# A change to a kernel

A Trainium2 kernel in raw Bass. Each change is traced through the code before it is run; then its result is given, and at the end why.

## The inputs

From the reference program:

~~~python
D_MODEL = 1024
BATCH = 1
SEQ = 128
DEPTH = 2
DEC_BATCH = 1
DEC_SEQ = 256
PAST_LEN = 128
F32 = jnp.float32
GRID_W = 64
BLOCK = 128
ROPE_BASE = 10000.0
NEG = -1e30
LN_EPS = 1e-5
RMS_EPS = 1e-6
HY_W = 256
HY_BANDS = 16
HY_EMB = 1 + 2 * HY_BANDS
HY_FFN = 64
HY_SIN_FREQ = 1.0
HY_FAST_DECAY = 0.3
HY_SLOW_DECAY = 1.5
HY_TARGET = 1e-2
WIN_HEADS = 4
WIN_KV_HEADS = 2
WIN_HD = 64
WINDOW = 128
RET_HEADS = 4
RET_DK = 64
RET_DV = 128
MLA_HEADS = 4
MLA_Q_LORA = 256
MLA_KV_LORA = 128
MLA_NOPE = 64
MLA_ROPE = 32
MLA_V = 64
N_EXPERTS = 16
N_GROUPS = 4
TOP_K = 2
D_EXPERT = 256
ROUTE_SCALE = 2.5
N_BRANCH = 4
ALPHA = (2.0 * DEPTH) ** 0.25
BETA = (8.0 * DEPTH) ** -0.25
COL_SIZES = (3 * HY_W,
             WIN_HEADS * WIN_HD, WIN_KV_HEADS * WIN_HD, WIN_KV_HEADS * WIN_HD,
             RET_HEADS * RET_DK, RET_HEADS * RET_DK, RET_HEADS * RET_DV, RET_HEADS * RET_DV,
             MLA_Q_LORA, MLA_KV_LORA, MLA_ROPE,
             N_BRANCH * D_MODEL)
~~~

The reference program's inputs, by name, type and shape:

~~~text
x_prompt: float32 [1, 128, 1024]
x_sample: float32 [1, 256, 1024]
cache_win_k: float32 [1, 2, 128, 2, 64]
cache_win_v: float32 [1, 2, 128, 2, 64]
cache_mla_ckv: float32 [1, 2, 128, 128]
cache_mla_krope: float32 [1, 2, 128, 32]
state_ret_fwd: float32 [1, 2, 4, 64, 128]
state_ret_bwd: float32 [1, 2, 4, 64, 128]
c: float32 [1, 1024]
c_ctx: float32 [1024]
w_ada: float32 [2, 1024, 6144]
b_ada: float32 [2, 6144]
w_in: float32 [2, 1024, 7328]
hy_conv_w: float32 [2, 3, 768]
hy_conv_b: float32 [2, 768]
hy_w1: float32 [2, 33, 64]
hy_b1: float32 [2, 64]
hy_w2: float32 [2, 64, 64]
hy_b2: float32 [2, 64]
hy_w3: float32 [2, 64, 1024]
hy_bias: float32 [2, 2, 256]
win_sink: float32 [2, 4]
ret_decay_fwd: float32 [2, 4]
ret_decay_bwd: float32 [2, 4]
mla_q_norm: float32 [2, 256]
mla_kv_norm: float32 [2, 128]
mla_w_uq: float32 [2, 256, 384]
mla_w_ukv: float32 [2, 128, 512]
w_br_a: float32 [2, 256, 1024]
w_br_b: float32 [2, 256, 1024]
w_br_c: float32 [2, 512, 1024]
w_br_d: float32 [2, 256, 1024]
w_out: float32 [2, 1024, 1024]
ln1_g: float32 [2, 1024]
ln1_b: float32 [2, 1024]
ln2_g: float32 [2, 1024]
ln2_b: float32 [2, 1024]
router_w: float32 [1024, 16]
router_b: float32 [16]
moe_w_gate: float32 [2, 16, 1024, 256]
moe_w_up: float32 [2, 16, 1024, 256]
moe_w_down: float32 [2, 16, 256, 1024]
~~~

## The kernel

This version passes the check below. Parts that the changes do not touch are left out, as marked.

~~~python
import math
from contextlib import ExitStack
import numpy as np
import concourse.bass as bass
from concourse import mybir
F32 = mybir.dt.float32
F32R = mybir.dt.float32r
BF16 = mybir.dt.bfloat16
ALU = mybir.AluOpType
ACT = mybir.ActivationFunctionType
AX = mybir.AxisListType
P = 128
D = 1024
DT = D // P
DEPTH = 2
LP, LS = 128, 256
TOK = LP + LS
NT = TOK // P
GRID_W = 64
SEG = ((0, LP), (LP, TOK))
HYC = 256
BANDS, HY_FFN = 16, 64
HY_EMB = 1 + 2 * BANDS
HEADS = 4
WIN_HD = 64
NOPE, ROPE, MV = 64, 32, 64
QK = NOPE + ROPE
DV = 128
N_EXPERTS, N_GROUPS, D_EXPERT = 16, 4, 256
EPG = N_EXPERTS // N_GROUPS
ROUTE_SCALE = 2.5
ALPHA = (2.0 * DEPTH) ** 0.25
LN_EPS, RMS_EPS = 1e-5, 1e-6
NEG = -1e30
TWO_PI_A = 6.28125
TWO_PI_B = 2.0 * math.pi - TWO_PI_A
ROUND = 1.5 * 2.0 ** 23
PI_BELOW = 3.1415925
SLOTS = 6
MIX_SLOTS = 4
SPLIT_SLOTS = 3
OUT_HELD = 4
BANKS = 8
ADA_UNITS = 4
ADA_BLOCKS = 6 * D // (ADA_UNITS * P)
ADA_FIRST = 2 * D // (ADA_UNITS * P)
FT = 3
GROUP = 32
GROUPS = P // GROUP
def reader(unit):
    if unit.startswith("ada"):
        n = int(unit[3:])
        return f"a{n // ADA_UNITS}" if n % ADA_UNITS == ADA_UNITS - 1 else None
    if unit.startswith("out"):
        return f"out{NT - 1}1" if unit == f"out{DT - 1}" else None
    if unit.startswith("br"):
        return unit[:3] + "3"
    if unit[:2] in ("rv", "rg", "cq", "ck"):
        n = int(unit[2])
        return None if n % 2 == 0 else unit[:2] + (str(n // 2) if unit[0] == "r" else "") + str(NT - 1)
    if unit == "krope":
        return "krp"
    if unit[0] == "g" and unit[1:].isdigit():
        return "gate" + unit[1:]
    return unit
def gate(d, b):
    return (f"gate{d}{b}", [f"g{d}{b}"], [f"gate{d}{b}"])
def ada(n):
    return (f"a{n}", [f"ada{ADA_UNITS * n + i}" for i in range(ADA_UNITS)], [f"a{n}"])
def mod(n):
    return (f"m{n}", [], [f"m{n}"])
def stages():
    s = [ada(0), ada(1), ada(2), ada(3), mod(0), mod(1), mod(2), mod(3),
         ("hT", [], [f"hT{d}" for d in range(DT)]),
         ("fil1", [], ["fil1"]),
         ("hy", [f"hy{i}" for i in range(6)], [f"hy{i}" for i in range(6)]),
         ("fil2", [], ["fil2"]),
         ("rk", ["rk0", "rk1"], ["rk0", "rk1"]),
         ("rq", ["rq0", "rq1"], ["rq0", "rq1"]),
         ("fil3", [], [f"fil3{t}{o}" for t in range(FT) for o in range(2)]),
         ("vT", [], [f"vT{t}" for t in range(NT)]),
         ("rv0", ["rv0", "rv1"], [f"rv0{t}" for t in range(NT)]),
# ... lines 83 to 87 left out
         ("rg1", ["rg2", "rg3"], [f"rg1{t}" for t in range(NT)]),
         ("uT", [], [f"uT{t}" for t in range(NT)]),
         ("wq", ["wq0", "wq1"], ["wq0", "wq1"]),
         ("wk", ["wk"], ["wk"]),
         ("U1", [], [f"U1{f}" for f in range(FT)])]
    for h in range(HEADS):
        s += [(f"ra{h}", [], [f"ra{h}a", f"ra{h}b"])]
        s += [gate(0, h)]
        s += [(f"ro{h}", [], [f"ro{h}"])]
    s += [("yu", [], ["yu0", "yu1"]),
          ("kr", [], ["kr"]),
          ("qkrot", [], ["pq", "pk"]),
          ("kBo", [], ["kBo"]),
          ada(4),
          ("cq", ["cq0", "cq1"], [f"cq{t}" for t in range(NT)]),
          mod(4),
          ("ck", ["ck0", "ck1"], [f"ck{t}" for t in range(NT)]),
          ("krp", ["krope"], ["krp"]),
          ("rs", [], ["rsf", "rsb"])]
    for t in range(NT):
        s += [(f"sB{t}", [], [f"sB{t}{h}" for h in range(HEADS)])]
        if t == 1:
            s += [("dT", [], ["cqT0", "cqT1", "ckT", "krO"])]
        s += [[gate(1, 0)], [gate(1, 1), gate(1, 2)], [gate(1, 3), gate(2, 0)]][t] + [ada(5 + t)]
        s += [(f"pB{t}", [], [f"pB{t}{h}" for h in range(HEADS)]), mod(5 + t), (f"oB{t}", [], [f"oB{t}"])]
    s += [("qD", [], [f"qD{h}" for h in range(HEADS)]),
          ("rK", [], ["rK"]),
          ("kD", [], [f"kD{h}" for h in range(HEADS)]),
          ("vD", [], ["vD0", "vD1"]),
          ("rD", [], ["rD0", "rD1"]),
          ada(8), mod(8)]
    for t in range(NT):
        s += [(f"sD{t}", [], [f"sD{t}{h}" for h in range(HEADS)])]
        s += [[gate(2, 1), gate(2, 2)], [gate(2, 3), gate(3, 0)], [gate(3, 1), gate(3, 2)]][t] + [ada(9 + t)]
        s += [(f"pD{t}", [], [f"pD{t}{h}" for h in range(HEADS)]), mod(9 + t), (f"oD{t}", [], [f"oD{t}"])]
    s += [gate(3, 3),
          ("ycT", [], [f"ycT{k}" for k in range(4)]),
          ]
    for d in range(DT):
        if d >= 4:
            s += [gate(d, b) for b in range(4)]
        s += [(f"br{d}", [f"br{d}a", f"br{d}b"], [f"br{d}{b}" for b in range(4)])]
    s += [("g1", [], [f"g1{c}{h}" for c in range(2) for h in range(2)]),
          ("out", [f"out{k}" for k in range(DT)], [f"out{t}{h}" for t in range(NT) for h in range(2)]),
          ("g2", [], [f"g2{c}{h}" for c in range(2) for h in range(2)]),
          ("h2T", [], [f"h2T{d}" for d in range(DT)]),
          ("rt", [], ["rt"]),
# ... lines 135 to 137 left out
UNITS = [u for _, us, _ in stages() for u in us]
JOBS = [j for _, _, js in stages() for j in js]
UNIT_AT = {u: i for i, u in enumerate(UNITS)}
UNITS_BEFORE = [len(UNITS[s::MIX_SLOTS]) if s < MIX_SLOTS else 0 for s in range(SLOTS)]
UNITS_LAYER = [n + N_EXPERTS for n in UNITS_BEFORE]
MOE_SLOT = [(MIX_SLOTS + j) % SLOTS for j in range(SLOTS)]
IN_UNITS = ([f"hy{i}" for i in range(6)] + ["rk0", "rk1", "rq0", "rq1"] + [f"rv{i}" for i in range(4)]
            + [f"rg{i}" for i in range(4)] + ["wq0", "wq1", "wk", "cq0", "cq1", "ck0", "ck1", "krope"]
            + [f"g{d}{b}" for d in range(DT) for b in range(4)])
SPLIT_UNITS = [u for u in UNITS if u in IN_UNITS]
HALF_UNITS = [u for u in SPLIT_UNITS if reader(u) is None]
ITEMS = [i for n, us, _ in stages() if us for i in ([n] if n[0] == "a" else us)]
SPLIT_AHEAD = {ITEMS[i - 1]: u for i, u in enumerate(ITEMS) if u in SPLIT_UNITS and i and u != SPLIT_UNITS[0]}
SUM_JOBS = [f"sum{t}{h}" for t in range(NT) for h in range(2)]
JOB_AT = {j: i for i, j in enumerate(JOBS)}
JOBS_BEFORE = [len(JOBS[b::BANKS]) for b in range(BANKS)]
assert JOB_AT["cbT"] % BANKS > 1
GATE_BANK, UP_BANK, SUM_BANK = 0, 1, 2
JOBS_LAYER = [n + (2 * N_EXPERTS if b < SUM_BANK else 1) for b, n in enumerate(JOBS_BEFORE)]
JOB_AT |= {j: BANKS * JOBS_BEFORE[SUM_BANK + n] + SUM_BANK + n for n, j in enumerate(SUM_JOBS)}
PARTS = [("conv_w", 18), ("conv_b", 6), ("hy_bias", 4), ("hy_b1", 1), ("hy_b2", 1), ("hy_w1", HY_FFN),
         ("hy_w2", HY_FFN), ("decay", 12), ("q_norm", 2), ("b_ada", 48), ("sink", HEADS), ("kv_norm", 128),
         ("s0f", 2 * DV), ("s0b", 2 * DV), ("ctx_k", LP), ("ctx_v", 2 * WIN_HD), ("ctx_ckv", LP), ("ctx_kr", LP),
         ("w_uq", 2 * HEADS * QK), ("w_ukv", HEADS * (NOPE + MV))]
PART_AT = {}
_at = 0
for _n, _w in PARTS:
    PART_AT[_n] = (_at, _w)
    _at += _w
N_PARAM = _at
CONSTS = [("fwd_s", 2 * 2 * LS), ("fwd_p", 2 * LP), ("inv_s", 2 * 2 * LS), ("inv_p", 2 * LP), ("zT", TOK),
# ... lines 169 to 171 left out
CONST_AT = {}
_at = 0
for _n, _w in CONSTS:
    CONST_AT[_n] = (_at, _w)
    _at += _w
N_CONST = _at
def shape_constants():
    c = {}
    def dft(L):
        w = np.pi * (np.arange(L) + 0.5) / L
        a = np.arange(L)[:, None] * w[None, :]
        return np.cos(a), np.sin(a)
    def by_tile(a):
        return a.reshape(-1, P, a.shape[1]).transpose(1, 0, 2)
# ... lines 186 to 205 left out
    def swap(n, half):
        m = np.zeros((n, n))
        for i in range(n):
            j = i + half if (i // half) % 2 == 0 else i - half
            m[j, i] = 1.0
        return m
    def rope(rot):
        nf = rot // 4
        inv = np.float32(10000.0) ** (-np.arange(nf, dtype=np.float32) / nf)
        row = np.repeat(np.arange(LS // GRID_W, dtype=np.float32), GRID_W)
        col = np.tile(np.arange(GRID_W, dtype=np.float32), LS // GRID_W)
        ang = np.concatenate([row[:, None] * inv, col[:, None] * inv], -1)
        co, si = np.cos(ang).T, np.sin(ang).T
        return np.concatenate([co, co], 0), np.concatenate([-si, si], 0)
# ... lines 220 to 224 left out
    c["cos_b"], c["sin_b"] = np.tile(cb, (2, 1)), np.tile(sb, (2, 1))
# ... lines 226 to 237 left out
    for n, w in (("row_sel", 2), ("expert_sel", N_EXPERTS)):
        c[n] = np.tile(np.eye(GROUP)[:, :w], (GROUPS, 1))
    block = np.concatenate([np.asarray(c[n], np.float32).reshape(P, w) for n, w in CONSTS], 1)
# ... lines 241 to 243 left out
def build(nc, x_in, cond, units_ada, units_in, units_br, units_out, units_moe, params, hy_w3, ln_rows, router_w,
          router_b, consts, dist, hy_decay, y_prompt, y_sample, new_k, new_v, new_ckv, new_krope, new_rf, new_rb):
    x_dram = nc.dram_tensor("x_of_layer", [P, NT, D], F32, kind="Internal").ap()
    comb_dram = nc.dram_tensor("combine_rows", [N_EXPERTS, TOK], F32, kind="Internal").ap()
    with ExitStack() as ctx:
        def sb(name, shape):
            return ctx.enter_context(nc.sbuf_tensor(name, shape, F32))
        def raw_sem(name):
            return ctx.enter_context(nc.semaphore(name))
        psum = ctx.enter_context(nc.psum_tensor("psum", [P, BANKS, 512], F32))
# ... lines 254 to 256 left out
        X = sb("X", [P, NT, D])
        hT_at = nc.sbuf_base
        sb("hT", [P, DT, TOK])
# ... lines 260 to 267 left out
        R1 = sb("R1", [P, 10752])
        GR = sb("GR", [P, 6144])
        RE = sb("RE", [P, 3328])
# ... lines 271 to 293 left out
        def split(name, *shape):
            t = nc.alloc_sbuf_tensor_at(name, [P, *shape], F32R, offset=split_at[0])
            split_at[0] += 4 * int(np.prod(shape))
            assert split_at[0] <= mixers_end
            return t
# ... lines 299 to 307 left out
        def region(t, at, *shape):
            n = int(np.prod(shape))
            v = t[:, at:at + n]
            if len(shape) == 2:
                return v.rearrange("p (a b) -> p a b", a=shape[0])
            if len(shape) == 3:
                return v.rearrange("p (a b c) -> p a b c", a=shape[0], b=shape[1])
            return v
        def part(name):
            a, w = PART_AT[name]
            return prm[:, a:a + w]
        def const(name):
            a, w = CONST_AT[name]
            return cst[:, a:a + w]
        Kc, Ks = region(R1, 0, FT, 512), region(R1, 1536, FT, 512)
        zc = region(R1, 3072, 6, TOK)
        U = region(R1, 5376, FT, 2, HYC)
# ... lines 325 to 334 left out
        qD = region(R1, 2784, HEADS, TOK)
        kD = region(R1, 4320, HEADS, 512)
# ... lines 337 to 351 left out
        E = region(RE, 0, HEADS, 4, P)
        AT = region(RE, 2048, 2, 640)
        dst = region(RE, 2048, 6, P)
        S = region(RE, 0, HEADS, TOK)
        PT = region(RE, 1536, HEADS, TOK)
# ... lines 357 to 360 left out
        ycT = rv[:, :, :].rearrange("p a b -> p (a b)")[:, 0:4 * TOK].rearrange("p (a b) -> p a b", a=4)
        ident = const("ident")
        uq = part("w_uq").rearrange("p (a b) -> p a b", a=2)
        ukv = part("w_ukv").rearrange("p (a b) -> p a b", a=HEADS)
        comb = region(R1, 7680, NT, N_EXPERTS)
        combT = region(R1, 7680 + 64, TOK)
        scores = region(R1, 7680 + 512, NT * N_GROUPS, EPG)
        kout = region(R1, 9216, P)
        fc = region(RE, TOK, TOK)
        sqj = region(RE, 2048, 256)
        upd = region(RE, 0, 2, 512)
        mod_rows = ([region(R1, 512 * n, 512) for n in range(ADA_FIRST)]
                    + [region(R1, 9472 + 512 * (n % 2), 512) for n in range(ADA_FIRST, ADA_BLOCKS)])
        rows = region(R1, 7680 + 1024, 640)
        rt_rows = region(R1, 9472, TOK)
        comb_rows = comb_dram.rearrange("(a b) (c n) -> a b c n", b=2, c=1)
        slot_loaded = [raw_sem(f"slot_loaded{s}") for s in range(SLOTS)]
        layer_free = raw_sem("layer_free")
        filled = [raw_sem(f"bank_filled{b}") for b in range(BANKS)]
        drained = [raw_sem(f"bank_drained{b}") for b in range(BANKS)]
        zeros = ctx.enter_context(nc.sbuf_tensor("zeros", [P, 512], BF16))
        per_layer = {}
        def sem(name, increments):
            s = raw_sem(name)
            per_layer[name] = increments
            return s
        def nth(l, s, k):
            return l * per_layer[s.name] + k
# ... lines 389 to 465 left out
        def settle(eng):
            eng.sem_inc(settled, 1)
        def bank(job):
            return JOB_AT[job] % BANKS
        def filling(l, job):
            return l * JOBS_LAYER[bank(job)] + JOB_AT[job] // BANKS + 2
        def draining(l, job):
            return l * JOBS_LAYER[bank(job)] + JOB_AT[job] // BANKS + 1
        def slot_of(unit):
            return UNIT_AT[unit] % MIX_SLOTS
        def loading(l, unit):
            s = slot_of(unit)
            return l * (16 * UNITS_LAYER[s]) + 16 * (UNIT_AT[unit] // MIX_SLOTS + 1)
        def wait_read(eng, l, u):
            if (job := reader(u)) is not None:
                eng.wait_ge(filled[bank(job)], filling(l, job))
                psum[:, bank(job), :]
            elif u.startswith("ada"):
                n = int(u[3:])
                eng.wait_ge(ada_used, nth(l, ada_used, (ADA_UNITS - 1) * (n // ADA_UNITS) + n % ADA_UNITS + 1))
            elif u in HALF_UNITS:
                eng.wait_ge(half_used, nth(l, half_used, HALF_UNITS.index(u) + 1))
            else:
                eng.wait_ge(out_used, nth(l, out_used, int(u[3:]) + 1))
        block = ctx.enter_context(nc.Block())
        @block.sync
        def _(sp):
# ... lines 493 to 497 left out
            def source(l, u):
                if u.startswith("ada"):
                    return units_ada[l, int(u[3:])]
                if u.startswith("br"):
                    return units_br[l, 2 * int(u[2]) + "ab".index(u[3])]
                if u.startswith("out"):
                    return units_out[l, int(u[3:])]
                return units_in[l, IN_UNITS.index(u)]
            def slot(s):
                return ring[:, s, :, :].rearrange("p a b -> p (a b)")
            with sp.Fori(0, DEPTH) as l:
                for i, u in enumerate(UNITS):
                    s = i % MIX_SLOTS
                    if i >= MIX_SLOTS:
                        wait_read(sp, l, UNITS[i - MIX_SLOTS])
                    else:
                        sp.wait_ge(w_lo_ready, nth(l, w_lo_ready, MOE_SLOT.index(s) + 1))
# ... lines 515 to 534 left out
        def _(pe):
# ... lines 536 to 581 left out
            def turn_rows(job, parts):
                pe.wait_ge(drained[bank(job)], draining(l, job))
                o = psum[:, bank(job), :]
                at = 0
                for a in parts:
                    n, m = a.shape[0], a.shape[1]
                    i = nc.tensor.transpose(o[0:m, at:at + n], a, ident[0:n, 0:n])
                    at += n
                i.then_inc(filled[bank(job)], 1)
            def do_gate(d, b):
                project(f"g{d}{b}", f"gate{d}{b}")
# ... lines 593 to 633 left out
            def modulation_columns(n):
                pe.wait_ge(mod_rows_ready, nth(l, mod_rows_ready, n + 1))
                pe.wait_ge(drained[bank(f"m{n}")], draining(l, f"m{n}"))
                o = psum[:, bank(f"m{n}"), :]
                for j in range(ADA_UNITS):
                    i = mm(o[:, 2 * j:2 * j + 2], mod_rows[n][:, j * P:(j + 1) * P], const("row_sel"),
                           start=True, stop=True)
                i.then_inc(filled[bank(f"m{n}")], 1)
            def rows_of(job, col, ready):
                pe.wait_ge(mod_ready, nth(l, mod_ready, ready))
                for c in range(2):
                    for h in range(2):
                        pe.wait_ge(drained[bank(f"{job}{c}{h}")], draining(l, f"{job}{c}{h}"))
                        o = psum[:, bank(f"{job}{c}{h}"), :]
                        for d in range(4):
                            i = mm(o[:, d * P:(d + 1) * P],
                                   modT[:, col + 4 * h + d, c:c + 1].to_broadcast([P, P]), ident, start=True, stop=True)
                        i.then_inc(filled[bank(f"{job}{c}{h}")], 1)
# ... lines 652 to 668 left out
            def attend_turn(n, t):
                pe.wait_ge(prob_ready, nth(l, prob_ready, (0 if n == "B" else 3) + t + 1))
                for h in range(HEADS):
                    turn_rows(f"p{n}{t}{h}", [S[:, h, c * P:(c + 1) * P] for c in range(1 if t == 0 else 3)])
# ... lines 673 to 692 left out
            for name, us, js in stages():
# ... lines 694 to 777 left out
                elif name.startswith("ro"):
# ... lines 779 to 784 left out
                    A = AT[:, h % 2, :]
# ... lines 786 to 827 left out
                elif name == "qD":
                    pe.wait_ge(dT_ready, nth(l, dT_ready, 3))
                    for h in range(HEADS):
                        pe.wait_ge(drained[bank(f"qD{h}")], draining(l, f"qD{h}"))
                        o = psum[:, bank(f"qD{h}"), :]
                        for k in range(2):
                            i = mm(o[0:QK, 0:TOK], uq[:, k, h * QK:(h + 1) * QK], cqT[:, k, :],
                                   start=k == 0, stop=k == 1)
                        i.then_inc(filled[bank(f"qD{h}")], 1)
                elif name == "rK":
                    pe.wait_ge(krr_ready, nth(l, krr_ready, 1))
# ... lines 839 to 843 left out
                elif name == "kD":
                    for h in range(HEADS):
                        pe.wait_ge(drained[bank(f"kD{h}")], draining(l, f"kD{h}"))
                        o = psum[:, bank(f"kD{h}"), :]
                        w = ukv[:, h, 0:NOPE]
                        mm(o[0:NOPE, 0:TOK], w, ckvT, start=True, stop=True)
                        mm(o[0:NOPE, TOK:512], w, part("ctx_ckv"), start=True, stop=True).then_inc(filled[bank(f"kD{h}")], 1)
                elif name == "vD":
                    for x in range(2):
# ... lines 853 to 859 left out
                elif name == "rD":
                    pe.wait_ge(qD_ready, nth(l, qD_ready, 4))
                    for x in range(2):
                        pe.wait_ge(drained[bank(f"rD{x}")], draining(l, f"rD{x}"))
                        o = psum[:, bank(f"rD{x}"), :]
                        settle(pe)
                        for y in range(2):
                            i = mm(o[NOPE:QK, y * LS:(y + 1) * LS], const("perm_d")[NOPE:QK, :],
                                   qD[NOPE:QK, 2 * x + y, LP:TOK], start=True, stop=True)
                        i.then_inc(filled[bank(f"rD{x}")], 1)
                elif name[:2] in ("sB", "sD"):
                    n, t = name[1], int(name[2])
# ... lines 872 to 903 left out
                    for b, n in enumerate((2, 2, 4, 2)):
                        pe.wait_ge(drained[bank(f"br{d}{b}")], draining(l, f"br{d}{b}"))
                        o = psum[:, bank(f"br{d}{b}"), :]
                        for k in range(n):
                            w = (wa if at < 5 else wb)[:, at % 5, :]
                            i = mm(o[:, 0:TOK], w, src[at], start=k == 0, stop=k == n - 1)
                            at += 1
                        i.then_inc(filled[bank(f"br{d}{b}")], 1)
                elif name == "g1":
                    rows_of("g1", 16, 6)
                elif name == "g2":
                    rows_of("g2", 40, ADA_BLOCKS)
                elif name == "out":
                    pe.wait_ge(merged_ready, nth(l, merged_ready, 8))
                    for j in js:
                        pe.wait_ge(drained[bank(j)], draining(l, j))
                        psum[:, bank(j), :]
                    def out_product(k, t):
                        w = ring[:, slot_of(f"out{k}"), :, :].rearrange("p a b -> p (a b)")
                        for h in range(2):
                            i = mm(psum[:, bank(js[2 * t + h]), :], merged[:, k, t * P:(t + 1) * P],
                                   w[:, h * 512:(h + 1) * 512], start=k == 0, stop=k == DT - 1,
                                   skip_group_check=True)
                            if k == DT - 1:
                                i.then_inc(filled[bank(js[2 * t + h])], 1)
                        if k < DT - 1 and t == NT - 1:
                            i.then_inc(out_used, 1)
# ... lines 931 to 977 left out
            def down_tile(f, t):
                hi, lo = w_hi[:, (4 + f) % SPLIT_SLOTS, :], w_lo[:, (4 + f) % SPLIT_SLOTS, :]
                a_hi, a_lo = hid_hi[:, f, t * P:(t + 1) * P], hid_lo[:, f, t * P:(t + 1) * P]
                for h in range(2):
                    o, c = psum[:, SUM_BANK + 2 * t + h, :], slice(h * 512, (h + 1) * 512)
                    mm(o, a_hi, hi[:, c], start=False, stop=False, skip_group_check=True)
                    mm(o, a_hi, lo[:, c], start=False, stop=False, skip_group_check=True)
                    i = mm(o, a_lo, hi[:, c], start=False, stop=False, skip_group_check=True)
                return i
            def down(e, f):
                pe.wait_ge(w_lo_ready, l * (6 * N_EXPERTS) + e * 6 + SLOTS + 4 + f + 1)
                pe.wait_ge(hid_ready, l * 32 + e * 2 + f + 1)
                for t in range(NT):
                    i = down_tile(f, t)
                i.then_inc(down_used, 1)
            def close_tile(t):
                for b in (SUM_BANK + 2 * t, SUM_BANK + 2 * t + 1):
                    mm(psum[:, b, :], zeros[:, 0:P], zeros[:, :], start=False, stop=True,
                       skip_group_check=True).then_inc(filled[b], 1)
# ... lines 997 to 1028 left out
        def _(pool):
# ... lines 1030 to 1033 left out
            def product_s(order):
                pool.wait_ge(U_ready, nth(l, U_ready, 3 * order + 3))
                pool.wait_ge(K_ready, nth(l, K_ready, 6))
                if order == 1:
                    pool.wait_ge(filled[bank("yv1")], filling(l, "yv1"))
                    psum[:, bank("yv1"), :]
                o = slice(order * HYC, (order + 1) * HYC)
                nc.gpsimd.tensor_tensor(Ys, U[:, :, 0, :], Ks[:, :, o], ALU.mult)
                nc.gpsimd.tensor_tensor(hyB, U[:, :, 1, :], Kc[:, :, o], ALU.mult)
                pool.drain()
                nc.gpsimd.tensor_tensor(Ys, Ys, hyB, ALU.add).then_inc(Ys_ready, 1)
# ... lines 1045 to 1050 left out
            for name, us, js in stages():
# ... lines 1052 to 1070 left out
                elif name == "dT":
# ... lines 1072 to 1076 left out
                    pool.dma_start(new_krope[l], dtok[:, 0, 384:416]).then_inc(outs_stored, 16)
            wait_read(pool, l, SPLIT_UNITS[-1])
            pool.wait_ge(x_stored, nth(l, x_stored, 16))
            settle(pool)
# ... lines 1081 to 1098 left out
        def _(act):
            F = nc.scalar.activation
# ... lines 1101 to 1105 left out
            def rsqrt(a, b, value):
                act.wait_ge(var_ready, value)
                F(rstd[:, a:b], mv[:, a:b, 1], ACT.Ln)
                act.drain()
                return F(rstd[:, a:b], rstd[:, a:b], ACT.Exp, scale=-0.5)
            def next_var():
                var_turn[0] += 1
                return nth(l, var_ready, var_turn[0])
            def plain_norm(xn, t, value):
                rsqrt(NT + t, NT + t + 1, value)
                act.drain()
                F(nmean[:, t, 1:2], nmean[:, t, 0:1], ACT.Identity, scale=rstd[:, NT + t:NT + t + 1])
                act.drain()
                F(xn[:, t, :], X[:, t, :], ACT.Identity, scale=rstd[:, NT + t:NT + t + 1], bias=nmean[:, t, 1:2])
            def norms(xn):
                rsqrt(0, 1, next_var()).then_inc(rstd_ready, 1)
                rsqrt(1, 2, next_var()).then_inc(rstd_ready, 1)
                plain_norm(xn, 0, next_var())
                rsqrt(2, 3, next_var()).then_inc(rstd_ready, 1)
                plain_norm(xn, 1, next_var())
                plain_norm(xn, 2, next_var())
                act.drain().then_inc(xn_ready, 1)
            def take_gate(d, b):
                if d >= 4:
                    act.wait_ge(merged_ready, nth(l, merged_ready, d - 3))
                act.wait_ge(filled[bank(f"gate{d}{b}")], filling(l, f"gate{d}{b}"))
                F(gates[:, 4 * (d % 4) + b, :], psum[:, bank(f"gate{d}{b}"), 0:TOK], ACT.Sigmoid).then_inc(drained[bank(f"gate{d}{b}")], 1)
                act.drain().then_inc(gate_ready, 1)
            def high_part(e, j, layer_first=False):
                s = MOE_SLOT[j]
                act.wait_ge(slot_loaded[s], l * (16 * UNITS_LAYER[s]) + e * 16 + 16 * (UNITS_BEFORE[s] + 1))
                if layer_first:
                    pass
                elif j in (1, 2):
                    act.wait_ge(down_used, l * 32 + e * 2 + j)
                else:
                    b, n = {0: (UP_BANK, 0), 3: (GATE_BANK, 1), 4: (UP_BANK, 1), 5: (GATE_BANK, 2)}[j]
                    act.wait_ge(filled[b], l * JOBS_LAYER[b] + e * 2 + JOBS_BEFORE[b] + n + 1)
                F(w_hi[:, j % SPLIT_SLOTS, :], ring[:, s, :, :].rearrange("p a b -> p (a b)"), ACT.Copy)
                act.drain().then_inc(w_hi_ready, 1)
            def silu_gate(e, f):
                b = GATE_BANK
                act.wait_ge(filled[b], l * JOBS_LAYER[b] + e * 2 + JOBS_BEFORE[b] + f + 2)
                F(sg[:, f, :], psum[:, b, 0:TOK], ACT.Silu).then_inc(drained[b], 1)
                act.drain().then_inc(silu_ready, 1)
# ... lines 1151 to 1153 left out
            l = layer.enter_context(act.Fori(0, DEPTH))
            def high_of_unit(u):
                n = SPLIT_UNITS.index(u)
                act.wait_ge(slot_loaded[slot_of(u)], loading(l, u))
                if n >= 2:
                    wait_read(act, l, SPLIT_UNITS[n - 2])
                F(u_hi[:, n % 2, :], ring[:, slot_of(u), :, :].rearrange("p a b -> p (a b)"), ACT.Copy)
                act.drain().then_inc(u_hi_ready, 1)
            for name, us, js in stages():
                if name == "hT":
                    high_of_unit(SPLIT_UNITS[0])
                for item in [name] if name[0] == "a" else us:
                    if item in SPLIT_AHEAD:
                        high_of_unit(SPLIT_AHEAD[item])
                if name[0] == "a":
                    n = int(name[1:])
                    if n in (ADA_FIRST, ADA_FIRST + 1):
                        act.wait_ge(Yc_ready, nth(l, Yc_ready, 2))
                        act.wait_ge(Ys_ready, nth(l, Ys_ready, 2))
                    elif n > ADA_FIRST:
                        act.wait_ge(filled[bank(f"m{n - 2}")], filling(l, f"m{n - 2}"))
                        psum[:, bank(f"m{n - 2}"), :]
                    act.wait_ge(filled[bank(name)], filling(l, name))
                    F(mod_rows[n], psum[:, bank(name), :], ACT.Copy).then_inc(drained[bank(name)], 1)
                    act.drain().then_inc(mod_rows_ready, 1)
                elif name in ("hT", "h2T"):
                    act.wait_ge(mod_ready, nth(l, mod_ready, ADA_FIRST if name == "hT" else ADA_BLOCKS))
                    s, sc = (0, 8) if name == "hT" else (24, 32)
                    for d in range(1, DT, 2):
                        act.wait_ge(filled[bank(js[d])], filling(l, js[d]))
                        o = psum[:, bank(js[d]), :]
                        h = h32 if name == "hT" else h2
                        for c, (a, b) in enumerate(SEG):
# ... lines 1187 to 1189 left out
                        act.drain().then_inc(hT_odd, 1)
                        act.wait_ge(hT_even, nth(l, hT_even, (0 if name == "hT" else 4) + d // 2 + 1))
                        for dd in (d - 1, d):
                            F(x_hi[:, dd, :], h[:, dd, :], ACT.Copy)
# ... lines 1194 to 1199 left out
                elif name == "K":
                    for j in js:
                        f = int(j[2])
                        act.wait_ge(x_split, nth(l, x_split, DT))
                        act.wait_ge(filled[bank(j)], filling(l, j))
                        F((Kc if j[1] == "c" else Ks)[:, f, :], psum[:, bank(j), :], ACT.Copy).then_inc(drained[bank(j)], 1)
                        act.drain().then_inc(K_ready, 1)
                elif name == "vT":
# ... lines 1208 to 1223 left out
                elif name == "rk":
                    for j in range(2):
                        act.wait_ge(filled[bank(f"rk{j}")], filling(l, f"rk{j}"))
                        F(rk[:, j, :], psum[:, bank(f"rk{j}"), 0:TOK], ACT.Copy, scale=64.0 ** -0.5).then_inc(drained[bank(f"rk{j}")], 1)
                        act.drain().then_inc(rk_ready, 1)
                elif name == "rq":
                    for j in range(2):
                        act.wait_ge(filled[bank(f"rq{j}")], filling(l, f"rq{j}"))
                        F(rq[:, j, :], psum[:, bank(f"rq{j}"), 0:TOK], ACT.Copy).then_inc(drained[bank(f"rq{j}")], 1)
                        act.drain().then_inc(rq_ready, 1)
                elif name in ("rv0", "rv1"):
# ... lines 1235 to 1237 left out
                    for t in range(NT):
                        act.wait_ge(filled[bank(f"{name}{t}")], filling(l, f"{name}{t}"))
                        F(rv[:, t, c:c + 256], psum[:, bank(f"{name}{t}"), 0:256], ACT.Copy).then_inc(drained[bank(f"{name}{t}")], 1)
                        act.drain().then_inc(rv_ready, 1)
                elif name in ("rg0", "rg1"):
# ... lines 1243 to 1247 left out
                elif name in ("U0", "U1"):
                    for f in range(FT):
# ... lines 1250 to 1252 left out
                        act.wait_ge(filled[bank(f"{name}{f}")], filling(l, f"{name}{f}"))
                        F(U[:, f, :, :].rearrange("p a b -> p (a b)"), psum[:, bank(f"{name}{f}"), :], ACT.Copy).then_inc(drained[bank(f"{name}{f}")], 1)
                        act.drain().then_inc(U_ready, 1)
                elif name == "wq":
                    for j in range(2):
                        act.wait_ge(filled[bank(f"wq{j}")], filling(l, f"wq{j}"))
                        F(qB[:, j, :], psum[:, bank(f"wq{j}"), 0:TOK], ACT.Copy).then_inc(drained[bank(f"wq{j}")], 1)
                        act.drain().then_inc(qB_raw, 1)
                elif name == "wk":
                    act.wait_ge(filled[bank("wk")], filling(l, "wk"))
                    F(kB[:], psum[:, bank("wk"), 0:TOK], ACT.Copy).then_inc(drained[bank("wk")], 1)
                    act.drain().then_inc(kB_raw, 1)
                elif name.startswith("gate"):
# ... lines 1266 to 1268 left out
                elif name == "rs":
                    for x in range(2):
                        act.wait_ge(filled[bank(js[x])], filling(l, js[x]))
                        F(st_out[:, x, :], psum[:, bank(js[x]), :][0:64, :], ACT.Copy).then_inc(drained[bank(js[x])], 1)
                        act.drain().then_inc(st_ready, 1)
                    act.wait_ge(dtok_raw, nth(l, dtok_raw, 3))
# ... lines 1275 to 1294 left out
                elif name[:2] in ("pB", "pD"):
                    n = P if name[2] == "0" else TOK
                    for h in (1, 3):
                        act.wait_ge(filled[bank(js[h])], filling(l, js[h]))
                        F(PT[:, h, 0:n], psum[:, bank(js[h]), :][:, 0:n], ACT.Copy).then_inc(drained[bank(js[h])], 1)
                        act.drain().then_inc(PT_ready, 1)
                elif name == "dT":
# ... lines 1302 to 1305 left out
                    act.wait_ge(filled[bank("ckT")], filling(l, "ckT"))
                    F(ckvT, psum[:, bank("ckT"), 0:TOK], ACT.Copy).then_inc(drained[bank("ckT")], 1)
                    act.drain().then_inc(dT_ready, 1)
                elif name == "qD":
                    for h in range(HEADS):
                        act.wait_ge(filled[bank(js[h])], filling(l, js[h]))
                        F(qD[0:QK, h, :], psum[:, bank(js[h]), :][0:QK, 0:TOK], ACT.Copy).then_inc(drained[bank(js[h])], 1)
                        act.drain().then_inc(qD_ready, 1)
                elif name == "kD":
                    for h in range(HEADS):
                        act.wait_ge(filled[bank(js[h])], filling(l, js[h]))
                        F(kD[0:NOPE, h, :], psum[:, bank(js[h]), :][0:NOPE, :], ACT.Copy).then_inc(drained[bank(js[h])], 1)
                        act.drain().then_inc(kD_nope, 1)
                elif name == "vD":
# ... lines 1320 to 1347 left out
                elif name == "rt":
                    act.wait_ge(filled[bank("rt")], filling(l, "rt"))
                    F(rt_rows, psum[:, bank("rt"), 0:TOK], ACT.Copy).then_inc(drained[bank("rt")], 1)
                    act.drain().then_inc(rt_rows_ready, 1)
                elif name == "rl":
# ... lines 1353 to 1372 left out
        def _(dve):
            V = nc.vector
# ... lines 1375 to 1377 left out
            def variance(t, row):
                for h in range(2):
                    V.bn_stats(stats[:, t, h, :], X[:, t, h * 512:(h + 1) * 512])
                dve.drain()
                V.bn_aggr(mv[:, row, :], stats[:, t, :, :].rearrange("p a b -> p (a b)"))
                dve.drain()
                V.tensor_scalar(mv[:, row, 1:2], mv[:, row, 1:2], LN_EPS, None, ALU.add)
                if row >= NT:
                    V.tensor_scalar(nmean[:, t, 0:1], mv[:, row, 0:1], -1.0, None, ALU.mult)
                dve.drain().then_inc(var_ready, 1)
# ... lines 1388 to 1402 left out
            def product_c(order):
                dve.wait_ge(U_ready, nth(l, U_ready, 3 * order + 3))
                dve.wait_ge(K_ready, nth(l, K_ready, 6))
                o = slice(order * HYC, (order + 1) * HYC)
                V.tensor_tensor(Yc, U[:, :, 0, :], Kc[:, :, o], ALU.mult)
                V.tensor_tensor(hyA, U[:, :, 1, :], Ks[:, :, o], ALU.mult)
                dve.drain()
                V.tensor_tensor(Yc, Yc, hyA, ALU.subtract)
                dve.drain().then_inc(Yc_ready, 1)
            def scaled_sum(js, gbc, t):
                for h in range(2):
                    c = slice(h * 512, h * 512 + 512)
                    j = js[2 * t + h]
                    dve.wait_ge(filled[bank(j)], filling(l, j))
                    V.tensor_tensor(upd[:, h, :], psum[:, bank(j), :], gbc[:, min(t, 1), c],
                                    ALU.mult).then_inc(drained[bank(j)], 1)
                dve.drain()
                V.scalar_tensor_tensor(out=X[:, t, :], in0=X[:, t, :], scalar=ALPHA,
                                       in1=upd.rearrange("p a b -> p (a b)"), op0=ALU.mult, op1=ALU.add)
                dve.drain()
            def norm_rows(t, g_row):
                rs_turn[0] += 1
                dve.wait_ge(rstd_ready, nth(l, rstd_ready, rs_turn[0]))
                V.scalar_tensor_tensor(out=X[:, t, :], in0=X[:, t, :], scalar=mv[:, t, 0:1], in1=lnr[:, g_row, :],
                                       op0=ALU.subtract, op1=ALU.mult)
                dve.drain()
                V.scalar_tensor_tensor(out=X[:, t, :], in0=X[:, t, :], scalar=rstd[:, t:t + 1],
                                       in1=lnr[:, g_row + 1, :], op0=ALU.mult, op1=ALU.add)
                dve.drain()
# ... lines 1432 to 1444 left out
            def low_part(it, i, j):
                dve.wait_ge(w_hi_ready, l * (6 * N_EXPERTS) + it * 12 + 6 * i + j + 1)
                V.tensor_tensor(w_lo[:, j % SPLIT_SLOTS, :], ring[:, MOE_SLOT[j], :, :].rearrange("p a b -> p (a b)"),
                                w_hi[:, j % SPLIT_SLOTS, :].bitcast(F32), ALU.subtract)
                dve.drain().then_inc(w_lo_ready, 1)
# ... lines 1450 to 1464 left out
            def second_expert(it):
                for j in range(4):
                    low_part(it, 1, j)
                hidden(it, 1, 0)
                low_part(it, 1, 4)
                low_part(it, 1, 5)
                hidden(it, 1, 1)
# ... lines 1472 to 1475 left out
            def low_of_input(name, d):
                dve.wait_ge(x_hi_ready, nth(l, x_hi_ready, (0 if name == "hT" else DT) + d + 1))
                if name == "hT":
                    if d == 0:
                        dve.wait_ge(x_stored, nth(l, x_stored, 16))
                    V.tensor_tensor(x_lo[:, d, :], h32[:, d, :], x_hi[:, d, :].bitcast(F32), ALU.subtract)
                    dve.drain().then_inc(x_split, 1)
                else:
                    V.tensor_tensor(h_lo[:, d, :], h2[:, d, :], h_hi[:, d, :].bitcast(F32), ALU.subtract)
                    dve.drain().then_inc(h_split, 1)
            def low_of_unit(u):
                n = SPLIT_UNITS.index(u)
                dve.wait_ge(u_hi_ready, nth(l, u_hi_ready, n + 1))
                V.tensor_tensor(ring_lo[:, slot_of(u), :], ring[:, slot_of(u), :, :].rearrange("p a b -> p (a b)"),
                                u_hi[:, n % 2, :].bitcast(F32), ALU.subtract)
                dve.drain().then_inc(u_lo_ready, 1)
            for name, us, js in stages():
                if name == "hT":
                    low_of_unit(SPLIT_UNITS[0])
                for item in [name] if name[0] == "a" else us:
                    if name != "hy" and item in SPLIT_AHEAD:
                        low_of_unit(SPLIT_AHEAD[item])
                if name[0] == "m":
                    n = int(name[1:])
                    at = ADA_UNITS * n
                    m = modT[:, at:at + ADA_UNITS, :]
                    bias = part("b_ada")[:, at:at + ADA_UNITS].rearrange("p (a b) -> p a b", b=1).to_broadcast(
                        [P, ADA_UNITS, 2])
                    o = psum[:, bank(name), 0:2 * ADA_UNITS].rearrange("p (a b) -> p a b", b=2)
                    dve.wait_ge(filled[bank(name)], filling(l, name))
                    if at // DT in (1, 4):
# ... lines 1507 to 1537 left out
                        V.tensor_tensor(ftmp, psum[:, bank(j), :], hydec[:, t, :], ALU.mult).then_inc(drained[bank(j)], 1)
                        dve.drain()
                        c = slice(o * HYC, (o + 1) * HYC)
                        V.tensor_tensor(hs[:, t, c], ftmp[:, 0:HYC], ftmp[:, HYC:512], ALU.add)
                        V.tensor_tensor(hd[:, t, c], ftmp[:, 0:HYC], ftmp[:, HYC:512], ALU.subtract)
                        dve.drain().then_inc(taps_ready, 1)
                elif name == "hy":
                    cw = part("conv_w").rearrange("p (a b) -> p a b", a=6)
                    for n in range(6):
                        low_of_unit(SPLIT_AHEAD[us[n]])
                        dve.wait_ge(filled[bank(js[n])], filling(l, js[n]))
                        o = psum[:, bank(js[n]), :]
                        z = zc[:, n, :]
                        V.tensor_scalar(z, o[:, 0:TOK], cw[:, n, 1:2], part("conv_b")[:, n:n + 1], ALU.mult, ALU.add)
                        dve.drain()
                        for a, b in SEG:
                            V.scalar_tensor_tensor(out=z[:, a + 1:b], in0=o[:, a:b - 1], scalar=cw[:, n, 0:1],
                                                   in1=z[:, a + 1:b], op0=ALU.mult, op1=ALU.add)
                        dve.drain()
# ... lines 1557 to 1594 left out
                elif name.startswith("ra"):
# ... lines 1596 to 1606 left out
                    A = AT[:, h % 2, :]
# ... lines 1608 to 1670 left out
                elif name in ("cq", "ck"):
                    for t in range(NT):
                        dve.wait_ge(filled[bank(f"{name}{t}")], filling(l, f"{name}{t}"))
                        o = psum[:, bank(f"{name}{t}"), :]
                        if name == "cq":
                            V.tensor_copy(dtok[:, t, 0:256], o[:, 0:256]).then_inc(drained[bank(f"cq{t}")], 1)
                        else:
                            V.tensor_copy(vB[:, t, :], o[:, 0:P])
                            V.tensor_copy(dtok[:, t, 256:384], o[:, P:256]).then_inc(drained[bank(f"ck{t}")], 1)
                            dve.drain().then_inc(dtok_raw, 1)
                            dve.sem_inc(vB_ready, 1)
# ... lines 1682 to 1739 left out
                    V.tensor_copy(krr, psum[:, bank("krp"), 0:TOK]).then_inc(drained[bank("krp")], 1)
# ... lines 1741 to 1794 left out
                elif name == "rl":
                    dve.wait_ge(scores_ready, nth(l, scores_ready, 1))
                    G = NT * N_GROUPS
# ... lines 1798 to 1803 left out
                    def ranks(v, n, rank, big, ties):
# ... lines 1805 to 1807 left out
                        B = big.rearrange("p (g e a) -> p g e a", e=EPG, a=EPG)
                        T = ties.rearrange("p (g e a) -> p g e a", e=EPG, a=EPG)
# ... lines 1810 to 1870 left out
def kernel(**inputs):
# ... lines 1872 to 1874 left out
    def k_tiles(w):
        n = w.shape[2] // P
        return np.ascontiguousarray(w.reshape(w.shape[0], DT, P, n, P).transpose(0, 3, 2, 1, 4)).reshape(
            w.shape[0], n, P, DT * P)
    def k_halves(w):
        n = w.shape[2] // 256
        return w.reshape(w.shape[0], 2, DT // 2, P, n, 256).transpose(0, 4, 1, 3, 2, 5).reshape(
            w.shape[0], 2 * n, P, DT * P)
    w_in = a["w_in"]
    at = np.cumsum([0, 768, 256, 128, 128, 256, 256, 512, 512, 256, 128, 32, 4096])
    hy, wq, wk, wv, rq, rk, rv, rg, cq, ck, kr, g = (w_in[:, :, at[i]:at[i + 1]] for i in range(12))
# ... lines 1886 to 1914 left out
    def rows(x, n=P, at=0):
        out = np.zeros((DEPTH, P, int(np.prod(x.shape[2:]))), np.float32)
        out[:, at:at + x.shape[1]] = x.reshape(x.shape[0], x.shape[1], -1)
        return out
    def wide(x):
        return np.broadcast_to(x[:, None], (DEPTH, P) + x.shape[1:])
    def pairs(x):
        return np.stack([np.repeat(x[:, [2 * j, 2 * j + 1]], 64, 1) for j in range(2)], 2)
    def state(x):
        return x[0].reshape(DEPTH, 2, 2, 64, DV).transpose(0, 2, 3, 1, 4).reshape(DEPTH, P, 2, DV)
# ... lines 1925 to 1943 left out
    blocks = []
# ... lines 1945 to 1954 left out
    args = {n: nc.dram_tensor(n, v.shape, mybir.dt.from_np(v.dtype), kind="ExternalInput").ap()
# ... lines 1956 to 1959 left out
    for n, shape in outs.items():
        args[n] = nc.dram_tensor(n, shape, F32, kind="ExternalOutput").ap()
# ... lines 1962 to 1968 left out
~~~

## The check

Each version is built for the chip and then run in the instruction-level simulator with its race detector on. The run must end, and the outputs must be finite and agree with the reference within bounds. A version can fail by a data race, a semaphore race, a deadlock, NaN or inf, wrong values, a read of memory that it has not written, or a refusal by the build. The simulator fills memory that was never written with NaN and refuses most reads of bytes that still belong to an earlier tile.

## Change 1, to the kernel above

~~~diff
--- before.py
+++ after.py
@@ -41,7 +41,7 @@
 SPLIT_SLOTS = 3
 OUT_HELD = 4
 BANKS = 8
-ADA_UNITS = 4
+ADA_UNITS = 2
 ADA_BLOCKS = 6 * D // (ADA_UNITS * P)
 ADA_FIRST = 2 * D // (ADA_UNITS * P)
 FT = 3
@@ -70,7 +70,7 @@
 def mod(n):
     return (f"m{n}", [], [f"m{n}"])
 def stages():
-    s = [ada(0), ada(1), ada(2), ada(3), mod(0), mod(1), mod(2), mod(3),
+    s = [ada(n) for n in range(ADA_FIRST)] + [mod(n) for n in range(ADA_FIRST)] + [
          ("hT", [], [f"hT{d}" for d in range(DT)]),
          ("fil1", [], ["fil1"]),
          ("hy", [f"hy{i}" for i in range(6)], [f"hy{i}" for i in range(6)]),
@@ -94,35 +94,37 @@
         s += [(f"ra{h}", [], [f"ra{h}a", f"ra{h}b"])]
         s += [gate(0, h)]
         s += [(f"ro{h}", [], [f"ro{h}"])]
+    blocks = iter(range(ADA_FIRST, ADA_BLOCKS))
+    def block():
+        n = next(blocks)
+        return [ada(n)] + ([mod(n - 1)] if n > ADA_FIRST else [])
     s += [("yu", [], ["yu0", "yu1"]),
           ("kr", [], ["kr"]),
           ("qkrot", [], ["pq", "pk"]),
           ("kBo", [], ["kBo"]),
-          ada(4),
-          ("cq", ["cq0", "cq1"], [f"cq{t}" for t in range(NT)]),
-          mod(4),
-          ("ck", ["ck0", "ck1"], [f"ck{t}" for t in range(NT)]),
-          ("krp", ["krope"], ["krp"]),
+          ("cq", ["cq0", "cq1"], [f"cq{t}" for t in range(NT)]), *block(),
+          ("ck", ["ck0", "ck1"], [f"ck{t}" for t in range(NT)]), *block(),
+          ("krp", ["krope"], ["krp"]), *block(),
           ("rs", [], ["rsf", "rsb"])]
     for t in range(NT):
         s += [(f"sB{t}", [], [f"sB{t}{h}" for h in range(HEADS)])]
         if t == 1:
             s += [("dT", [], ["cqT0", "cqT1", "ckT", "krO"])]
-        s += [[gate(1, 0)], [gate(1, 1), gate(1, 2)], [gate(1, 3), gate(2, 0)]][t] + [ada(5 + t)]
-        s += [(f"pB{t}", [], [f"pB{t}{h}" for h in range(HEADS)]), mod(5 + t), (f"oB{t}", [], [f"oB{t}"])]
-    s += [("qD", [], [f"qD{h}" for h in range(HEADS)]),
+        for d, b in ([(1, 0)], [(1, 1), (1, 2)], [(1, 3), (2, 0)])[t]:
+            s += [gate(d, b), *block()]
+        s += [(f"pB{t}", [], [f"pB{t}{h}" for h in range(HEADS)]), (f"oB{t}", [], [f"oB{t}"])]
+    s += [("qD", [], [f"qD{h}" for h in range(HEADS)]), *block(),
           ("rK", [], ["rK"]),
-          ("kD", [], [f"kD{h}" for h in range(HEADS)]),
+          ("kD", [], [f"kD{h}" for h in range(HEADS)]), *block(),
           ("vD", [], ["vD0", "vD1"]),
-          ("rD", [], ["rD0", "rD1"]),
-          ada(8), mod(8)]
+          ("rD", [], ["rD0", "rD1"]), *block()]
     for t in range(NT):
         s += [(f"sD{t}", [], [f"sD{t}{h}" for h in range(HEADS)])]
-        s += [[gate(2, 1), gate(2, 2)], [gate(2, 3), gate(3, 0)], [gate(3, 1), gate(3, 2)]][t] + [ada(9 + t)]
-        s += [(f"pD{t}", [], [f"pD{t}{h}" for h in range(HEADS)]), mod(9 + t), (f"oD{t}", [], [f"oD{t}"])]
-    s += [gate(3, 3),
-          ("ycT", [], [f"ycT{k}" for k in range(4)]),
-          ]
+        for d, b in ([(2, 1), (2, 2)], [(2, 3), (3, 0)], [(3, 1), (3, 2)])[t]:
+            s += [gate(d, b)] + (block() if (d, b) != (3, 2) else [])
+        s += [(f"pD{t}", [], [f"pD{t}{h}" for h in range(HEADS)]), (f"oD{t}", [], [f"oD{t}"])]
+    s += [mod(ADA_BLOCKS - 1), gate(3, 3),
+          ("ycT", [], [f"ycT{k}" for k in range(4)])]
     for d in range(DT):
         if d >= 4:
             s += [gate(d, b) for b in range(4)]
@@ -146,8 +148,19 @@
             + [f"g{d}{b}" for d in range(DT) for b in range(4)])
 SPLIT_UNITS = [u for u in UNITS if u in IN_UNITS]
 HALF_UNITS = [u for u in SPLIT_UNITS if reader(u) is None]
-ITEMS = [i for n, us, _ in stages() if us for i in ([n] if n[0] == "a" else us)]
-SPLIT_AHEAD = {ITEMS[i - 1]: u for i, u in enumerate(ITEMS) if u in SPLIT_UNITS and i and u != SPLIT_UNITS[0]}
+SPLIT_AT = {}
+_read, _next = set(), 0
+for _n, _us, _ in stages():
+    SPLIT_AT[_n] = []
+    for _more in ([], _us[:-1]):
+        _read |= set(_more)
+        while (_n[0] not in "ampo" and _next < len(SPLIT_UNITS)
+               and (_next < 2 or SPLIT_UNITS[_next - 2] in _read)
+               and UNITS[UNIT_AT[SPLIT_UNITS[_next]] - MIX_SLOTS] in _read):
+            SPLIT_AT[_n].append(SPLIT_UNITS[_next])
+            _next += 1
+    _read |= set(_us)
+assert _next == len(SPLIT_UNITS)
 SUM_JOBS = [f"sum{t}{h}" for t in range(NT) for h in range(2)]
 JOB_AT = {j: i for i, j in enumerate(JOBS)}
 JOBS_BEFORE = [len(JOBS[b::BANKS]) for b in range(BANKS)]
@@ -369,8 +382,8 @@
         fc = region(RE, TOK, TOK)
         sqj = region(RE, 2048, 256)
         upd = region(RE, 0, 2, 512)
-        mod_rows = ([region(R1, 512 * n, 512) for n in range(ADA_FIRST)]
-                    + [region(R1, 9472 + 512 * (n % 2), 512) for n in range(ADA_FIRST, ADA_BLOCKS)])
+        mod_rows = ([region(R1, ADA_UNITS * P * n, ADA_UNITS * P) for n in range(ADA_FIRST)]
+                    + [region(R1, 9472 + ADA_UNITS * P * (n % 2), ADA_UNITS * P) for n in range(ADA_FIRST, ADA_BLOCKS)])
         rows = region(R1, 7680 + 1024, 640)
         rt_rows = region(R1, 9472, TOK)
         comb_rows = comb_dram.rearrange("(a b) (c n) -> a b c n", b=2, c=1)
@@ -910,7 +923,7 @@
                             at += 1
                         i.then_inc(filled[bank(f"br{d}{b}")], 1)
                 elif name == "g1":
-                    rows_of("g1", 16, 6)
+                    rows_of("g1", 16, 3 * DT // ADA_UNITS)
                 elif name == "g2":
                     rows_of("g2", 40, ADA_BLOCKS)
                 elif name == "out":
@@ -1160,11 +1173,8 @@
                 F(u_hi[:, n % 2, :], ring[:, slot_of(u), :, :].rearrange("p a b -> p (a b)"), ACT.Copy)
                 act.drain().then_inc(u_hi_ready, 1)
             for name, us, js in stages():
-                if name == "hT":
-                    high_of_unit(SPLIT_UNITS[0])
-                for item in [name] if name[0] == "a" else us:
-                    if item in SPLIT_AHEAD:
-                        high_of_unit(SPLIT_AHEAD[item])
+                for u in SPLIT_AT.get(name, []):
+                    high_of_unit(u)
                 if name[0] == "a":
                     n = int(name[1:])
                     if n in (ADA_FIRST, ADA_FIRST + 1):
@@ -1174,7 +1184,7 @@
                         act.wait_ge(filled[bank(f"m{n - 2}")], filling(l, f"m{n - 2}"))
                         psum[:, bank(f"m{n - 2}"), :]
                     act.wait_ge(filled[bank(name)], filling(l, name))
-                    F(mod_rows[n], psum[:, bank(name), :], ACT.Copy).then_inc(drained[bank(name)], 1)
+                    F(mod_rows[n], psum[:, bank(name), 0:ADA_UNITS * P], ACT.Copy).then_inc(drained[bank(name)], 1)
                     act.drain().then_inc(mod_rows_ready, 1)
                 elif name in ("hT", "h2T"):
                     act.wait_ge(mod_ready, nth(l, mod_ready, ADA_FIRST if name == "hT" else ADA_BLOCKS))
@@ -1490,11 +1500,9 @@
                                 u_hi[:, n % 2, :].bitcast(F32), ALU.subtract)
                 dve.drain().then_inc(u_lo_ready, 1)
             for name, us, js in stages():
-                if name == "hT":
-                    low_of_unit(SPLIT_UNITS[0])
-                for item in [name] if name[0] == "a" else us:
-                    if name != "hy" and item in SPLIT_AHEAD:
-                        low_of_unit(SPLIT_AHEAD[item])
+                if name != "hy":
+                    for u in SPLIT_AT.get(name, []):
+                        low_of_unit(u)
                 if name[0] == "m":
                     n = int(name[1:])
                     at = ADA_UNITS * n
@@ -1544,7 +1552,8 @@
                 elif name == "hy":
                     cw = part("conv_w").rearrange("p (a b) -> p a b", a=6)
                     for n in range(6):
-                        low_of_unit(SPLIT_AHEAD[us[n]])
+                        if n < len(SPLIT_AT["hy"]):
+                            low_of_unit(SPLIT_AT["hy"][n])
                         dve.wait_ge(filled[bank(js[n])], filling(l, js[n]))
                         o = psum[:, bank(js[n]), :]
                         z = zc[:, n, :]
~~~

### Trace

1. The diff, in order.
- `ADA_UNITS` 4→2: `ADA_BLOCKS` 12→24 and `ADA_FIRST` 4→8.
- The stage head generates a0..a7 and m0..m7.
- `block()` emits `a{n}`, then `m{n-1}`, at new places; `mod(ADA_BLOCKS - 1)` closes. Job order and banks move.
- `SPLIT_AHEAD` becomes `SPLIT_AT`, which fixes when `u_hi` and `ring_lo` are written.
- `mod_rows` become 256 wide in R1.
- `rows_of("g1", ...)` waits for 3*8/2 = 12 instead of 6.
- ACT and DVE walk `SPLIT_AT`; ACT copies 256 PSUM columns.
- DVE in `hy` guards its low part by the list length.

2. Are exactly 16 late blocks emitted? cq, ck, krp give 3 (a8..a10). The B gates give 1+2+2 = 5 (a11..a15). qD, kD, rD give 3 (a16..a18). The D gates give 2+2+1 = 5 (a19..a23), with (3,2) skipped. That is 16, so `next` never runs out. Mods 8..22 come from blocks and m23 from the tail. All 24 exist once.

3. Totals. ada units stay 48, so units outside the moved region keep their residue modulo 4. Jobs grow by 12 a + 12 m = 24 = 3*8, so `JOB_AT["cbT"] % BANKS` is unchanged and the assert holds. The six `out` jobs stay consecutive and fall in six distinct banks.

4. modT columns. `at = 2*n` gives 0..46 with two each, 48 columns. `at // DT in (1, 4)` selects n = 4..7 and 16..19, whole scale chunks. g1 reads columns 16..23, made by m8..m11, so 12 is the right count. hT waits for 8 mods, columns 0..15.

5. mod_rows. The first eight take R1 0..2047, the same extent as before. The late ones take 9472..9727 and 9728..9983, inside the old 9472..10495. Does `a{n}` overwrite rows still read? For n = 10 ACT waits for `filled` of m8; the order is a9, m8, krp, a10, so PE reaches m8 first. a8 and a9 wait for `Yc_ready` 2 and `Ys_ready` 2. m23 reads 9728..9983 later than the old last mod did, after oD2. DVE waits for m23's fill before gate33, ycT and br0, and ACT's gate33 writes `gates`. `rt_rows` at 9472 comes after g1, out and g2. The printed writers do not overlap this read.

6. PSUM extent. PE reads `mod_rows[n][:, j*P:(j+1)*P]` for j = 0, 1 and writes columns 0..3. DVE reads `0:2*ADA_UNITS` = 0..3. ACT reads 0:256, matching the narrower block. The product itself is in `modulation`, left out, as is the host packing of `units_ada`; neither can be judged. The printed wait for an even ada unit is `(1)*(n//2) + 0 + 1`, one use per block: ada0→1, ada2→2, ada46→24. An odd unit waits for its block's fill. The declared increments of `ada_used`, `mod_ready` and `mod_rows_ready` are left out too.

7. `SPLIT_AT`, first trips. At hT, ada0..15 are read. hy0 (index 16, four back ada12) and hy1 (ada13) enter; hy2 needs hy0. At hy the second pass adds hy0..hy4 to `_read`, so hy2, hy3, hy4, hy5, rk0 enter; rk1 needs hy5. fil2 takes rk1, rk takes rq0, rq takes rq1 and rv0.

8. Can DVE in hy deadlock? At n=0 it wants low(hy2). ACT's high(hy2) waits for the fill of hy0, whose parts were made at hT. At n=1 low(hy3) waits for hy1, also made at hT. At n=2 low(hy4) waits for hy2, lowered at n=0. At n=4 low(rk0) waits for hy4, lowered at n=2. At n=5 the guard (5 < 5 false) skips. No cycle arises; the PE fills need no drain from this stage since fewer than eight jobs are involved.

9. Two-unit stages. In rq, ACT does high(rq1), then high(rv0), which waits for the read of rq0, already split in rk. In ck: ck0 was split in cq, and ck holds ck1 then krope. krope's load follows ada18 (after ada16), ada19 (after ada17, filled a8) and ck0's half use. PE passes a8 before ck and needs only ck0's parts for that use. DVE lowers ck1 before waiting on krope, so the second half can proceed.

10. Middle and last gates. g10 enters at krp (four back is ada19, read in a9). g11 enters at rs (ada21, a10), g12 at sB1 (ada23, a11), g13 at gate12. For g40 the unit four back is br2a, placed in stage br2, though its reader is `br23`, the last job of that stage. Do ACT and DVE stall PE there? br20..br23 need drains of the jobs eight earlier, br00..br03, from stage br0, so PE fills br23 alone. g41 enters at br3, g42 at gate41, g43 at gate42, g50 at gate43, g51 at br4. Outside hy no stage has over two units, so every split unit enters by its own stage and the final assert holds.

11. Buffer reuse. high(n) waits for PE's read of n-2, which itself follows low(n-2), so `u_hi[:, n % 2]` is safe. ring_lo's slot is written after `u_hi_ready`, behind `slot_loaded`, behind the read of the unit four back. The early hy1 write at hT uses `u_hi[:, 1]` and ring_lo slot 1. The load follows PE's read of ada13, after all PE work of the previous layer. Whether those bytes alias something live during hT is in left-out allocation lines.

12. New bank rotation. In the B loop the order is sB0 x4, gate10, a11, m10, pB0 x4, oB0; pB00 is seven after sB00, so its bank is one from before sB0; pB01 waits for sB00's drain, needed for the probabilities anyway. At t=1, sB1 x4 and dT x4 precede gate11, whose drain is sB10, taken before the gate. ck2 waits for pk's drain, an earlier stage. Each consumer runs earlier in the same stage order, so these waits close.

13. Weighing. No printed line yields a cycle, stale row or wrong count. The riskiest access is ACT's early split of a unit whose predecessor is read in the same stage (such as hy2..rk0 and krope), closed by `wait_read(act, l, SPLIT_UNITS[n - 2])` and the slot load, which PE can satisfy. What remains is unseen parameterisation of `modulation`, the packing and semaphore totals. The forecast is a pass.

Verdict before the run: it passes the check (chance of passing: 77 in 100).

### Result

The version passed the check.

## Why change 1 passed

A near version deadlocked:

~~~text
DeadlockException: Deadlock detected!
simulate(): machine quiescent with 7 timeline(s) still parked — deadlock:
  Core 0: PE waits for ACT, ACT waits for PE.
  The program has branches, so an instruction said to be still to come may never run.
  Core 0: PE is stuck at I-1492 (EventSemaphore, just before kernel.py:711): bank_drained0 (Sem115) is 3 and must be >= 4. ACT I-5556 (Activation, kernel.py:1186) adds 1 on each pass of its loop, and ACT is stuck in that loop at I-5605; 41 more instructions would add to it.
[cut]
~~~

From that version to this one:

~~~diff
--- before.py
+++ after.py
@@ -155,5 +155,6 @@
     for _more in ([], _us[:-1]):
         _read |= set(_more)
-        while (_n[0] not in "ampo" and _next < len(SPLIT_UNITS) and SPLIT_UNITS[max(_next - 2, 0)] in _read | {"hy0"}
+        while (_n[0] not in "ampo" and _next < len(SPLIT_UNITS)
+               and (_next < 2 or SPLIT_UNITS[_next - 2] in _read)
                and UNITS[UNIT_AT[SPLIT_UNITS[_next]] - MIX_SLOTS] in _read):
             SPLIT_AT[_n].append(SPLIT_UNITS[_next])
~~~

The riskiest point is where `SPLIT_AT` places `hy2`. `high_of_unit` runs `wait_read(act, l, SPLIT_UNITS[n - 2])`, so the high part of `hy2` waits until PE has filled job `hy0`. That fill comes after `hT` and `fil1` in PE's order. At `hT`, `ada14`, the unit four before `hy2`, is already read, so only the other condition holds `hy2` back. `(_next < 2 or SPLIT_UNITS[_next - 2] in _read)` exempts only `hy0` and `hy1`; `hy2` goes to stage `hy`, after PE can reach `hy0`.

The near version tested `in _read | {"hy0"}`. With `_next` = 2 that counts `hy0` as read, so `hy2` was split at `hT`. There ACT waits for the fill of `hy0` before its `hT` work. The message has PE waiting for `bank_drained0` >= 4. Bank 0 takes jobs 0, 8, 16 and 24, which are `a0`, `m0`, `hT0`, `fil1`, and `draining` of `fil1` is 24//8 + 1 = 4. PE is therefore at `fil1` and `hT0` has not been drained. ACT's branch drains only odd `hT` jobs, so likely DVE owes this drain and stands in `low_of_unit` for `hy2`; the visible message names only PE and ACT. The deciding rule, from the code: no in-order engine may wait for a fill that PE reaches only after that engine's own later work.

On a chip. No chip run of this version is shown, and a pass in the simulator leaves that open.

The trace in hindsight. The forecast was right. Steps 7 and 8 decided it: `hy2` enters in `hy`, not in `hT`, because `hy0` must be read first, and the DVE order inside `hy` then closes trip by trip. Step 13 names as the riskiest access the early split that the same `wait_read` guards, though no step says that placing `hy2` at `hT`, two stages earlier, would deadlock. One remark in step 10 is false as written: outside `hy`, the stage `out` also has over two units, namely eight, but none of them is a split unit, so its conclusion stands. Step 6 left `modulation`, the packing of `units_ada` and the semaphore totals open, and step 11 left the aliasing of the early `hy1` write open. The pass settles these for the simulator's check.

To carry over. When a static schedule decides how early an engine prepares a buffer, check at each placement that the fill it waits for does not come after work the same engine, or one waiting on it, still owes; check the first index past the exempt ones by hand.
